# A change to a kernel

A Trainium2 kernel in raw Bass. Each change is traced through the code before it is run; then its result is given, and at the end why.

## The inputs

From the reference program:

~~~python
D_MODEL = 1024
BATCH = 1
SEQ = 256
DEPTH = 2
CHUNK = 64
EPS = 1e-6
GMLP_BLOCK = 128
A_HEADS = 4
A_WIDTH = D_MODEL // 2
A_HEAD_DIM = A_WIDTH // A_HEADS
POOL_WINDOWS = (2, 4, 8, 16)
B_GROUPS = len(POOL_WINDOWS)
B_WIDTH = D_MODEL // 2
B_GROUP_DIM = B_WIDTH // B_GROUPS
AB_IN_WIDTH = 2 * A_WIDTH + B_WIDTH
AB_OUT_WIDTH = A_WIDTH + B_WIDTH
RWKV_HEAD_DIM = 64
RWKV_HEADS = D_MODEL // RWKV_HEAD_DIM
DECAY_RANK = max(32, round(1.8 * D_MODEL ** 0.5 / 32) * 32)
AAA_RANK = max(32, round(1.8 * D_MODEL ** 0.5 / 32) * 32)
MV_RANK = max(32, round(1.3 * D_MODEL ** 0.5 / 32) * 32)
GATE_RANK = max(32, round(0.6 * D_MODEL ** 0.8 / 32) * 32)
GN_EPS = 64e-5
FFN_HIDDEN = ((8 * D_MODEL // 3 + 255) // 256) * 256
N_EVEN = (DEPTH + 1) // 2
N_ODD = DEPTH // 2
DEPTH_2 = 1
CONV_DIM = 1024
CONV_KERNEL = 31
N_HEADS = 8
QK_NOPE_DIM = 128
QK_ROPE_DIM = 64
V_HEAD_DIM = 128
Q_LORA_RANK = 384
KV_LORA_RANK = 256
ROPE_THETA = 10000.0
Q_BLOCK = 128
N_BRANCHES = 2
def setup_inputs(seed=0):
    out = dict(first_inputs(seed))
    for name, value in second_inputs(seed + 1).items():
        if name != "x":
            out[name + "_2"] = value
    return out
def setup_inputs(seed=0):
    import zlib
    import numpy as np
    out = dict(_drawn_inputs(seed))
    spreads = {}
    factors = {'ffn_norm': 2.889,
     'final_norm': 2.98,
     'sgu_gain': 6.13,
     'rwkv_w1': 8.0,
     'rwkv_w2': 8.0,
     'rwkv_a0': 3.2,
     'rwkv_a1': 3.386,
     'rwkv_a2': 3.439,
     'rwkv_k_k': 3.658,
     'rwkv_ln_w': 3.125,
     'rwkv_ln_b': 6.662,
     'b_ada_2': 3.875,
     'g_pre_mix_2': 7.677,
     'g_post_mix_2': 28.172,
     'g_pre_mlp_2': 24.687,
     'g_post_mlp_2': 30.048,
     'conv_b_2': 64.0,
     'conv_norm_g_2': 44.976,
     'conv_norm_b_2': 200.0,
     'q_norm_g_2': 8.0,
     'kv_norm_g_2': 8.0}
    for name, (base, spread) in spreads.items():
        noise = np.random.default_rng([zlib.crc32(name.encode()), seed]).standard_normal(out[name].shape)
        drawn = base * np.exp(spread * noise) if base else spread * noise
        out[name] = __import__('jax').numpy.asarray(drawn.astype(out[name].dtype))
    for name, factor in factors.items():
        out[name] = (out[name] * factor).astype(out[name].dtype)
    return out
~~~

## The kernel

This version passes the check below. Parts that the changes do not touch are left out, as marked.

~~~python
from contextlib import ExitStack
import numpy as np
import concourse.bass as bass
from concourse import mybir
F32 = mybir.dt.float32
F32R = mybir.dt.float32r
I32 = mybir.dt.int32
ACT = mybir.ActivationFunctionType
ALU = mybir.AluOpType
AX_X = mybir.AxisListType.X
P = 128
D = 1024
SEQ = 256
NT = SEQ // P
KT = D // P
# ... lines 16 to 18 left out
FC = 256
NFFN = FFN // FC
DFF = 4096
NMLP = DFF // FC
# ... lines 23 to 33 left out
SLOT = 2048
# ... lines 35 to 197 left out
def B(name):
    return BASE.get(name, 0)
IN_ORDER = (1, 2, 0)
OUT_ORDER = ((1, 1), (0, 1), (0, 0), (1, 0))
O_ORDER = ((0, 0), (1, 0), (0, 1), (1, 1))
class Plan:
    def __init__(self):
        self.uses, self.loads, self.next = [0, 0, 0], [0, 0, 0], 2
        self.order, self.at = [], {}
        self.spared = [0, 0, 0]
# ... lines 208 to 211 left out
        self.at[name] = (s, self.uses[s], self.loads[s], width)
# ... lines 213 to 216 left out
        self.at[name] = (list(self.uses), list(self.loads))
# ... lines 218 to 261 left out
def build(nc, A, masks_d, pool_d, out):
    plan = make_plan()
    ctx = ExitStack()
    with ctx:
# ... lines 266 to 268 left out
        def S(name):
            name = HOME.get(name, name)
            if name not in sems:
                sems[name] = ctx.enter_context(nc.semaphore(name.replace(".", "_")))
            return sems[name]
# ... lines 274 to 277 left out
        wh, wh_plain = rounded("wh", [P, 3, SLOT])
        wl, wl_plain = rounded("wl", [P, 3, SLOT])
        h = sb("h", [P, NT, D])
        xh = sb("xh", [P, KT, SEQ], F32R)
        xl, xl_plain = rounded("xl", [P, KT, SEQ])
        gh, gh_plain = rounded("gh", [P, 2, SEQ])
        gl, gl_plain = rounded("gl", [P, 2, SEQ])
# ... lines 285 to 290 left out
        def latent(part, kt):
            return ((lq_hi, lq_lo)[part] if kt < 3 else (gh, gl)[part])[:, kt % 3, :]
# ... lines 293 to 299 left out
        ps = ctx.enter_context(nc.psum_tensor("ps", [P, 8, 512], F32))
# ... lines 301 to 311 left out
        def mask_two(first, second):
            o, step = MI[first], MI[second] - MI[first]
# ... lines 314 to 329 left out
        ccol, unused, first = sm(8), sm(1), sm(1)
# ... lines 331 to 336 left out
        silu = W3(10, NT, 0, 512)
        hmid = W3(10, NT, 512, 512)
# ... lines 339 to 348 left out
        lo_ready = [S(f"lo_ready{i}") for i in range(3)]
        w_used = [S(f"w_used{i}") for i in range(3)]
        def f32(ap):
            return ap.bitcast(F32)
        def used(eng, name):
            s, use, _, _ = plan.at[name]
            eng.wait_ge(w_used[s], use + 1)
# ... lines 356 to 386 left out
        def _(sp):
            def load_block(name):
# ... lines 389 to 395 left out
                if use:
                    sp.wait_ge(lo_ready[s], use)
                for src, dst in sources(name):
                    sp.dma_start(dst, src).then_inc(raw_loaded[s], 16)
            def in_place(name):
                s, use, _, _ = plan.at[name]
                sp.wait_ge(w_used[s], use)
                sp.dma_start(wl_plain[:, s * SLOT:(s + 1) * SLOT].rearrange("p (a n) -> p a n", a=4), kblock(SRC["o"], name[1] * 512, 512, name[2]))\
                  .then_inc(raw_loaded[s], 16)
            def in_pieces(name, g):
                s, use, _, _ = plan.at[name]
                sp.wait_ge(w_used[s], use)
# ... lines 408 to 451 left out
            def load_ffn(l):
                uses, _ = plan.at[f"ffn{l}"]
                gate, up, down = A["ffn_w_gate"][l], A["ffn_w_up"][l], A["ffn_w_down"][l]
                def load_gu(c):
                    n0 = c * FC if isinstance(c, int) else sp.snap(c * FC)
                    for k in range(2):
                        dst = raw[:, k, :].rearrange("p (a n) -> p a n", a=4)
                        sp.wait_ge(lo_ready[k], uses[k] + c)
                        for j, w in enumerate((gate, up)):
                            sp.dma_start(dst[:, :, j * FC:(j + 1) * FC],
                                         w[k * 512:(k + 1) * 512, bass.ds(n0, FC)].rearrange("(a p) n -> p a n", p=P))\
                              .then_inc(raw_loaded[k], 16)
                def load_down(c, s, use):
                    r0 = c * FC if isinstance(c, int) else sp.snap(c * FC)
                    sp.wait_ge(lo_ready[s], uses[s] + use)
                    sp.dma_start(raw[:, s, :].rearrange("p (a n) -> p a n", a=2),
                                 down[bass.ds(r0, FC), :].rearrange("(a p) n -> p a n", p=P))\
# ... lines 469 to 481 left out
            def load_mlp():
                uses, _ = plan.at["mlp"]
                up, down = A["w_mlp_in_2"][0], A["w_mlp_out_2"][0]
                def load_up(s, c, use):
                    n0 = c * FC if isinstance(c, int) else sp.snap(c * FC)
                    sp.wait_ge(lo_ready[s], uses[s] + use)
                    sp.dma_start(raw[:, s, :].rearrange("p (a n) -> p a n", a=KT),
                                 up[:, bass.ds(n0, FC)].rearrange("(a p) n -> p a n", p=P)).then_inc(raw_loaded[s], 16)
                def load_down(c, s, use):
                    r0 = c * FC if isinstance(c, int) else sp.snap(c * FC)
                    sp.wait_ge(lo_ready[s], uses[s] + use)
                    sp.dma_start(raw[:, s, :].rearrange("p (a n) -> p a n", a=2),
                                 down[bass.ds(r0, FC), :].rearrange("(a p) n -> p a n", p=P)).then_inc(raw_loaded[s], 16)
                load_up(0, 0, 0)
                load_up(1, 1, 0)
                with sp.Fori(0, NMLP // 2 - 1) as i:
# ... lines 498 to 501 left out
                load_down(NMLP - 2, 2, NMLP - 2)
                load_down(NMLP - 1, 0, NMLP // 2)
# ... lines 504 to 514 left out
            for name in plan.order[4:]:
                if name in ("ffn0", "ffn1"):
                    load_ffn(int(name[3]))
                elif name == "mlp":
# ... lines 519 to 580 left out
        def _(pe):
            def mm3(o, lh, ll, rh, rl, start, stop):
                pe.matmul(o, lh, rh, start=start, stop=False)
                pe.matmul(o, ll, rh, start=False, stop=False)
                return pe.matmul(o, lh, rl, start=False, stop=stop)
# ... lines 586 to 590 left out
            def arrive(name):
                s, use, _, _ = plan.at[name]
                pe.wait_ge(lo_ready[s], use + 1)
                return s
            def half(s, kts, outs, n, start, stop, j0=0):
                for t in range(NT):
                    for j, kt in enumerate(kts):
                        w = slice((j0 + j) * n, (j0 + j + 1) * n)
                        m = mm3(outs[t], xh[:, kt, tok(t)], xl[:, kt, tok(t)], wh[:, s, w], wl[:, s, w],
                                start and j == 0, stop and j == len(kts) - 1)
                return m
            def quarter(s, kts, t, o, start, stop):
                for j, kt in enumerate(kts):
                    w = slice(j * 512, (j + 1) * 512)
                    m = mm3(o, xh[:, kt, tok(t)], xl[:, kt, tok(t)], wh[:, s, w], wl[:, s, w], start and j == 0, stop and j == len(kts) - 1)
                return m
            def linear(what, xname, n_chunks, xcount=0, n=512, free=None, after=None, by_tile=False, c0=0):
                for c in range(c0, n_chunks):
                    if free:
                        free(c)
                    o = [ps[:, 2 * t + c if by_tile else 2 * (c % 2) + t, 0:n] for t in range(NT)]
                    for k in range(2):
# ... lines 613 to 615 left out
                        half(s, range(4 * k, 4 * k + 4), o, n, k == 0, k == 1).then_inc(w_used[s], 1)
# ... lines 617 to 639 left out
            def hidden_transposes(name):
                for t in range(NT):
                    for j in range(2):
                        m = pe.transpose(ps[:, 6, j * SEQ + t * P:j * SEQ + (t + 1) * P], hmid[:, t, j * P:(j + 1) * P], ident)
                m.then_inc(S(name + ".mT"), 1)
            def down_part(s, j, first):
                for t in range(NT):
                    for n in range(2):
                        w = slice(j * D + n * 512, j * D + (n + 1) * 512)
                        m = mm3(ps[:, 2 * t + n, :], gh[:, j, tok(t)], gl[:, j, tok(t)], wh[:, s, w], wl[:, s, w], first and j == 0, False)
                return m
            def last_down(name):
                for t in range(NT):
                    for n in range(2):
                        for j in range(2):
                            w = slice(j * D + n * 512, j * D + (n + 1) * 512)
                            m = mm3(ps[:, 2 * t + n, :], xh[:, j, tok(t)], xl[:, j, tok(t)], wh[:, 0, w], wl[:, 0, w], False, j == 1)
                        if (t, n) == (NT - 1, 1):
                            m.then_inc(w_used[0], 1)
                        else:
                            m.then_inc(S(name + ".out"), 1)
            def ffn_loop(l, added):
                f = f"ffn{l}"
                uses, _ = plan.at[f]
                def gu_half(k, c, b):
                    pe.wait_ge(lo_ready[k], uses[k] + c + 1)
                    pe.wait_ge(lo_ready[k], uses[k] + 1)
                    m = half(k, range(4 * k, 4 * k + 4), [ps[:, b, :], ps[:, b + 1, :]], 512, k == 0, k == 1)
                    m.then_inc(w_used[k], 1)
                def body(i, first, before_last=False):
                    if not first:
                        pe.wait_ge(S(f + ".h"), B(f + ".h") + i + 1)
                    gu_half(0, i + 1, 4)
                    pe.wait_ge(S(f + ".h"), B(f + ".h") + i + 1)
                    pe.wait_ge(S(f + ".h"), B(f + ".h") + 1)
                    hidden_transposes(f)
                    gu_half(1, i + 1, 4)
                    pe.wait_ge(S(f + ".gl"), B(f + ".gl") + i + 1)
                    pe.wait_ge(lo_ready[2], uses[2] + i + 1)
                    pe.wait_ge(lo_ready[2], uses[2] + 1)
                    down_part(2, 0, first)
                    if before_last:
                        pe.wait_ge(S(f + ".h"), B(f + ".h") + i + 2)
                        hidden_transposes(f)
                    down_part(2, 1, first).then_inc(w_used[2], 1)
                pe.wait_ge(S(f + ".xl"), B(f + ".xl") + 4)
                pe.wait_ge(lo_ready[0], uses[0] + 1)
# ... lines 687 to 690 left out
                m.then_inc(w_used[0], 1)
                pe.wait_ge(S(f + ".xl"), B(f + ".xl") + 8)
                gu_half(1, 0, 0)
                body(0, True)
                with pe.Fori(1, NFFN - 2) as i:
                    body(i, False)
                body(NFFN - 2, False, True)
                pe.wait_ge(S(f + ".gl"), B(f + ".gl") + NFFN)
                pe.wait_ge(lo_ready[0], uses[0] + NFFN + 1)
                last_down(f)
            def mlp_loop():
                uses, _ = plan.at["mlp"]
                def up(s, use, t, kts=range(KT)):
                    if t == 0:
                        pe.wait_ge(lo_ready[s], uses[s] + use + 1)
                        pe.wait_ge(lo_ready[s], uses[s] + 1)
                    for kt in kts:
                        m = mm3(ps[:, 4 + s, t * FC:(t + 1) * FC], xh[:, kt, tok(t)], xl[:, kt, tok(t)],
                                wh[:, s, kt * FC:(kt + 1) * FC], wl[:, s, kt * FC:(kt + 1) * FC],
# ... lines 710 to 730 stand in the diff
                    up(1, 0, 0, range(0, 4))
                    pe.wait_ge(S("pre2.xl"), B("pre2.xl") + 4)
                    up(0, 0, 0, range(4, KT))
                    tile_transposes("pre2", 1)
                    up(1, 0, 0, range(4, KT))
                    spin(7, 6)
                    pe.wait_ge(S("pre2.xl"), B("pre2.xl") + 6)
                    up(0, 0, 1, range(0, 4))
                    pe.wait_ge(S("pre2.xl"), B("pre2.xl") + 8)
                    up(0, 0, 1, range(4, KT))
                    up(1, 0, 1, range(0, 4))
# ... lines 742 to 757 stand in the diff
            def turn(dst, src, nk=P):
                return pe.transpose(dst, src, masks[0:nk, 0:nk])
            pe.wait_ge(S("ones"), B("ones") + 1)
            for _ in range(12):
                pe.matmul(ps[:, 1, 0:P], ones[:, :], ones[:, :], start=True, stop=True)
            pe.wait_ge(S("masks"), B("masks") + 16)
            pe.wait_ge(S("rows"), B("rows") + 16 * 2)
            turn(ps[:, 0, 0:P], W(6, 0, P))
            turn(ps[:, 0, P:P + 5], W(6, P, P)[0:5, :], 5).then_inc(S("cols_T"), 1)
            pe.wait_ge(S("x_loaded"), B("x_loaded") + 16)
            raw_transposes("mix0", range(4))
            spin(1, 8)
            def late_columns():
                pe.wait_ge(S("conv_rows"), B("conv_rows") + 16)
                for kt in range(KT):
                    m = turn(ps[:, 4, kt * CK:(kt + 1) * CK], W(6, 256 + kt * P, P)[0:CK, :], CK)
# ... lines 774 to 779 left out
            def in_product(c, k):
                s = arrive(("ab_in", c, k))
                o = [ps[:, in_bank[c] + t, :] for t in range(NT)]
                half(s, range(4 * k, 4 * k + 4), o, 512, k == 0, k == 1).then_inc(w_used[s], 1)
            pe.wait_ge(S("cols"), B("cols") + 1)
            pe.wait_ge(S("mix0.xl"), B("mix0.xl") + 2)
            pe.wait_ge(S("in0.lo"), B("in0.lo") + 1)
# ... lines 787 to 790 left out
            half(s0, range(2, 4), o0, 512, False, False, 2).then_inc(w_used[s0], 1)
# ... lines 792 to 828 left out
            def out_product(c, k, tiles=range(NT)):
# ... lines 830 to 832 left out
                if tiles[-1] == NT - 1:
                    m.then_inc(w_used[s], 1)
# ... lines 835 to 859 left out
            for part, x in enumerate((hT, xx)):
                for t in range(NT):
# ... lines 862 to 867 left out
                    for kt in range(KT):
                        first, last = part == 0 and kt == 0, part == 1 and kt == KT - 1
                        pe.matmul(ps[:, 2 * t, 0:P], x[:, kt, tok(t)], rank_wa[part][:, kt, :], start=first, stop=last)
                        m = pe.matmul(ps[:, 2 * t + 1, 0:GRANK], x[:, kt, tok(t)], rank_g[part][:, kt, :], start=first, stop=last)
# ... lines 872 to 910 left out
            for n, what in enumerate("krv"):
# ... lines 912 to 916 left out
                linear(what, "rkv.xl", 2, xcount=8 * n, free=rkv_free, after=between[n])
# ... lines 918 to 1161 left out
            def o_part(c, k, t, js=range(4)):
                s = arrive(("o", c, k))
                for j in js:
                    kt, w = 4 * k + j, slice(j * 512, (j + 1) * 512)
                    m = mm3(ps[:, 2 * c + t, :], xh[:, kt, tok(t)], xl[:, kt, tok(t)], wh[:, s, w], wl[:, s, w],
                            kt == 0, kt == KT - 1)
                if t == NT - 1 and js[-1] == 3:
                    m.then_inc(w_used[s], 1)
# ... lines 1170 to 1209 left out
            def first_glu():
# ... lines 1211 to 1224 left out
                quarter(s0, range(0, 4), 1, o[1], True, False).then_inc(w_used[s0], 1)
                pe.wait_ge(S("pre.xl"), B("pre.xl") + 8)
                quarter(s1, range(4, 8), 1, o[1], False, True).then_inc(w_used[s1], 1)
# ... lines 1228 to 1242 left out
            linear("glu", "pre.xl", 4, c0=1, free=glu_free, after={(1, 0): turn_u(0), (1, 1): gate_rows, (2, 0): turn_u(1), (3, 0): turn_u(2)})
            for n, nw in ((0, QL), (1, KL + ROPE)):
                pe.wait_ge(S("glu"), B("glu") + 2 * (n + 3))
                o = [ps[:, 2 * (n % 2) + t, 0:nw] for t in range(NT)]
                for k in range(2):
                    s = arrive(("lat", n, k))
                    half(s, range(4 * k, 4 * k + 4), o, nw, k == 0, k == 1).then_inc(w_used[s], 1)
# ... lines 1250 to 1268 left out
            linear("gate", "pre.xl", 4, free=gate_free)
            pe.wait_ge(S("gatev"), B("gatev") + 6)
            pe.wait_ge(S("lq.xl"), B("lq.xl") + 3)
            for j in range(4):
                s = arrive(("uq", j))
                w4 = [x[:, s, 0:3 * 384].rearrange("p (k i c) -> p k i c", k=3, i=2) for x in (wh, wl)]
                if j >= 2:
                    pe.wait_ge(S("qn"), B("qn") + j - 1)
                for i in range(2):
                    for kt in range(3):
                        mm3(ps[:, j % 2, i * SEQ:(i + 1) * SEQ], w4[0][:, kt, i, 0:NOPE], w4[1][:, kt, i, 0:NOPE],
# ... lines 1280 to 1282 left out
                for t in range(NT):
                    for kt in range(3):
                        m = mm3(ps[:, 2 + t, j * P:(j + 1) * P], latent(0, kt)[:, tok(t)], latent(1, kt)[:, tok(t)],
                                w4[0][:, kt, :, NOPE:NOPE + ROPE], w4[1][:, kt, :, NOPE:NOPE + ROPE], kt == 0, kt == 2)
                m.then_inc(w_used[s], 1)
# ... lines 1288 to 1298 left out
            for j in range(2):
                s = arrive(("ukv", j))
                w4 = [x[:, s, :].rearrange("p (k i c) -> p k i c", k=2, i=4) for x in (wh, wl)]
# ... lines 1302 to 1307 left out
                for i in range(4):
                    for kt in range(2):
                        m = mm3(ps[:, bk + i // 2, (i % 2) * SEQ:(i % 2 + 1) * SEQ], w4[0][:, kt, i, 0:NOPE], w4[1][:, kt, i, 0:NOPE],
# ... lines 1311 to 1314 left out
                for t in range(NT):
                    for kt in range(2):
                        m = mm3(ps[:, bk + 2 + t, :], latent(0, 3 + kt)[:, tok(t)], latent(1, 3 + kt)[:, tok(t)],
                                w4[0][:, kt, :, NOPE:NOPE + VD], w4[1][:, kt, :, NOPE:NOPE + VD], kt == 0, kt == 1)
                m.then_inc(w_used[s], 1)
# ... lines 1320 to 1342 left out
            def conv_taps(i):
                batch = PE_TAPS[i * TAP_BATCH:(i + 1) * TAP_BATCH]
                pe.wait_ge(S("diag"), B("diag") + i * TAP_BATCH + len(batch))
                for d, (kt, k) in zip(diags[i % 2], batch):
# ... lines 1347 to 1385 left out
            for c in range(2):
# ... lines 1387 to 1393 left out
                half(s, range(2, 4), o, 512, False, False, 2).then_inc(w_used[s], 1)
# ... lines 1395 to 1399 left out
                half(s, range(4, 8), o, 512, False, True).then_inc(w_used[s], 1)
# ... lines 1401 to 1409 left out
            linear("conv_out", "cv.xl", 2, free=lambda c: pe.wait_ge(S("yb"), B("yb") + 2 * (c + 1)),
                   after={(1, 0): lambda: mixed_transposes((0, 1))})
            def out_part(c, k, t):
                s = arrive(("out", c, k))
                hi, lo = spare[c] if k else (wh[:, s, :], wl[:, s, :])
                for j in range(4):
                    kt, w = 4 * k + j, slice(j * 512, (j + 1) * 512)
                    m = mm3(ps[:, 2 * t + c, :], xh[:, kt, tok(t)], xl[:, kt, tok(t)], hi[:, w], lo[:, w], kt == 0, kt == KT - 1)
# ... lines 1418 to 1422 left out
            out_part(1, 0, 1).then_inc(w_used[plan.at["out", 1, 0][0]], 1)
# ... lines 1424 to 1426 left out
            out_part(0, 0, 1).then_inc(w_used[plan.at["out", 0, 0][0]], 1)
# ... lines 1428 to 1432 left out
        def _(act):
# ... lines 1434 to 1438 left out
            def split_hi(s, use, loaded, width=SLOT, spared=0):
                act.wait_ge(raw_loaded[s], loaded)
                if not isinstance(use, int) or use > 0:
                    act.wait_ge(w_used[s], use - spared)
                if not isinstance(use, int):
                    act.wait_ge(raw_loaded[s], 16)
                act.activation(wh[:, s, 0:width], raw[:, s, 0:width], ACT.Copy).then_inc(hi_ready[s], 1)
            def split(*names):
                for name in names:
                    s, use, loaded, width = plan.at[name]
                    split_hi(s, use, loaded, width)
# ... lines 1450 to 1487 left out
            def split_in_place(name):
                s, use, loaded, _ = plan.at[name]
                act.wait_ge(raw_loaded[s], loaded)
                act.wait_ge(w_used[s], use)
                act.activation(wh[:, s, :], wl_plain[:, s * SLOT:(s + 1) * SLOT], ACT.Copy).then_inc(hi_ready[s], 1)
# ... lines 1493 to 1499 left out
            def ffn_loop(f, uses, loads, per, fn, before_gh=None, after_gh=None, after_first=None):
                def gu(k, c):
                    split_hi(k, uses[k] + c, loads[k] + per[k] * c + per[k])
                def body(i, last):
                    if last:
                        split_hi(0, uses[0] + NFFN, loads[0] + per[0] * NFFN + per[2])
                    else:
                        gu(0, i + 1)
                    act.wait_ge(w_used[1], uses[1] + i + 1)
                    if not isinstance(i, int):
                        act.wait_ge(S(f + ".h"), B(f + ".h") + i)
                        act.wait_ge(S(f + ".h"), B(f + ".h") + 1)
                    elif i > 0:
                        act.wait_ge(S(f + ".h"), B(f + ".h") + i)
                    for t in range(NT):
                        act.activation(silu[:, t, :], ps[:, FFN_BANK(i) + t, 0:FC], fn, scale=nrs[f][:, t:t + 1]).then_inc(S(f + ".act"), 1)
                    if not last:
                        gu(1, i + 1)
                    elif before_gh:
                        before_gh()
                    act.wait_ge(S(f + ".mT"), B(f + ".mT") + i + 1)
                    if not last:
                        act.wait_ge(w_used[2], uses[2] + i)
                    act.wait_ge(S(f + ".mT"), B(f + ".mT") + 1)
                    act.activation((xh if last else gh)[:, 0:2, :], ps[:, 6, :].rearrange("p (a n) -> p a n", a=2), ACT.Copy).then_inc(S(f + ".gh"), 1)
                    if not last:
                        split_hi(2, uses[2] + i, loads[2] + per[2] * i + per[2])
                    elif after_gh:
                        after_gh()
                for n in range(3):
                    body(n, False)
                    if after_first:
                        after_first(n)
                with act.Fori(3, NFFN - 1) as i:
                    body(i, False)
                body(NFFN - 1, True)
            def mlp_loop():
                uses, loads = plan.at["mlp"]
# ... lines 1538 to 1574 stand in the diff
            act.dma_start(masks[:, MHEAD:NMASK], masks_d[:, MHEAD:NMASK]).then_inc(S("more_masks"), 16)
            act.wait_ge(S("ones"), B("ones") + 1)
            act.activation(first, ones[:, 0:1], ACT.Identity)
            act.wait_ge(S("cols"), B("cols") + 1)
            s0, _, loaded, _ = plan.at["ab_in", 1, 0]
            norm_hi("mix0", "mix_norm", 0, kps=(0,))
            act.wait_ge(raw_loaded[s0], loaded)
            act.activation(wh[:, s0, 0:D], raw[:, s0, 0:D], ACT.Copy).then_inc(S("in0.hi"), 1)
            norm_hi("mix0", "mix_norm", 0, kps=(1,))
            act.activation(wh[:, s0, D:2 * D], raw[:, s0, D:2 * D], ACT.Copy).then_inc(hi_ready[s0], 1)
            norm_hi("mix0", "mix_norm", 0, kps=(2, 3))
            split(("ab_in", 1, 1), ("ab_in", 2, 0))
            act.wait_ge(S("masks"), B("masks") + 16)
            norm_std("mix0", "x_loaded", 16)
            split(("ab_in", 2, 1))
            act.wait_ge(S("mix0.rs"), B("mix0.rs") + 1)
            za = W3(0, NT)
# ... lines 1592 to 1620 left out
            split_hi(0, u_[0], l_[0] + 32)
            split_hi(1, u_[1], l_[1] + 32)
# ... lines 1623 to 1836 left out
            split_hi(0, u_[0], l_[0] + 32)
# ... lines 1838 to 1840 left out
            split_hi(1, u_[1], l_[1] + 32)
# ... lines 1842 to 1849 left out
            def second_glu_block():
# ... lines 1851 to 1853 left out
                act.wait_ge(w_used[s], use)
                act.activation(wh[:, s, 0:1024], raw[:, s, 0:1024], ACT.Copy).then_inc(S("glu.half"), 1)
                act.activation(wh[:, s, 1024:SLOT], raw[:, s, 1024:SLOT], ACT.Copy).then_inc(hi_ready[s], 1)
# ... lines 1857 to 1961 left out
            def diag_taps(i):
# ... lines 1963 to 1965 left out
                for d, (kt, k) in zip(diags[i % 2], batch):
# ... lines 1967 to 2061 left out
            for n in range(2):
                split_hi(n, u_[n], l_[n] + 16, spared=plan.spared[n])
# ... lines 2064 to 2093 left out
            for t in range(NT):
                for c in range(2):
                    if (t, c) == (NT - 1, 1):
                        act.wait_ge(w_used[0], u_[0] + NMLP // 2 + 1)
# ... lines 2098 to 2107 left out
        def _(v):
# ... lines 2109 to 2113 left out
            def split_lo(s, use, width=SLOT):
                v.wait_ge(hi_ready[s], use + 1)
                if not isinstance(use, int):
                    v.wait_ge(hi_ready[s], 1)
                v.tensor_tensor(wl[:, s, 0:width], raw[:, s, 0:width], f32(wh[:, s, 0:width]), ALU.subtract).then_inc(lo_ready[s], 1)
            def split(*names):
                for name in names:
                    s, use, _, width = plan.at[name]
                    split_lo(s, use, width)
            def spare_lo(n):
                s, use, _, _ = plan.at["out", n, 1]
                v.wait_ge(hi_ready[s], use + 1)
                v.tensor_tensor(spare[n][1][:, :], raw[:, s, :], f32(spare[n][0][:, :]), ALU.subtract).then_inc(lo_ready[s], 1)
# ... lines 2127 to 2143 left out
            def norm_lo(name, gain, base, kps=range(4)):
                for kp in kps:
                    v.wait_ge(S(name + ".xh"), B(name + ".xh") + 2 * kp + 2)
                    for j in range(2):
                        kt = 2 * kp + j
                        v.scalar_tensor_tensor(out=xl[:, kt, :], in0=ps[:, 4 + kp, j * SEQ:(j + 1) * SEQ], scalar=col(gain, base + kt),
                                               in1=f32(xh[:, kt, :]), op0=ALU.mult, op1=ALU.subtract).then_inc(S(name + ".xl"), 1)
# ... lines 2151 to 2168 left out
            def modulated_lo(name, t, k):
                o, tk = slice(4 * k, 4 * k + 4), slice(t * P, (t + 1) * P)
                v.tensor_tensor(xl[:, o, tk], hT_of[name][:, o, tk], f32(xh[:, o, tk]), ALU.subtract).then_inc(S(name + ".xl"), 2)
            def copy_lo(name, banks, kps=range(4)):
                for kp, b in enumerate(banks):
# ... lines 2174 to 2177 left out
                    v.tensor_tensor(xl[:, o, :], ps[:, b, :].rearrange("p (a n) -> p a n", a=2), f32(xh[:, o, :]), ALU.subtract)\
                     .then_inc(S(name + ".xl"), 2)
            def down_done(f, uses, t, c):
                if (t, c) == (NT - 1, 1):
                    v.wait_ge(w_used[0], uses[0] + NFFN + 1)
# ... lines 2183 to 2205 left out
            def ffn_loop(f, uses, ride=(0, 0, 0, 0), before_gl=None):
                def body(i, last):
                    split_lo(0, uses[0] + i + 1)
                    if not (isinstance(i, int) and i == 0):
                        v.wait_ge(S(f + ".mT"), B(f + ".mT") + i)
                    for t in range(NT):
                        v.wait_ge(S(f + ".act"), B(f + ".act") + i * 2 + t + 1)
                        if not isinstance(i, int):
                            v.wait_ge(S(f + ".act"), B(f + ".act") + 1)
                        m = v.scalar_tensor_tensor(out=hmid[:, t, :], in0=ps[:, FFN_BANK(i) + t, FC:2 * FC], scalar=nrs[f][:, t:t + 1],
                                                   in1=silu[:, t, :], op0=ALU.mult, op1=ALU.mult)
                    m.then_inc(S(f + ".h"), 1)
                    if not last:
                        ada(ride[0])
                        split_lo(1, uses[1] + i + 1)
                        ada(ride[1])
                    elif before_gl:
                        before_gl()
                    v.wait_ge(S(f + ".gh"), B(f + ".gh") + i + 1)
                    if not isinstance(i, int):
                        v.wait_ge(S(f + ".gh"), B(f + ".gh") + 1)
                    hi, lo = (xh, xl) if last else (gh, gl)
                    v.tensor_tensor(lo[:, 0:2, :], ps[:, 6, :].rearrange("p (a n) -> p a n", a=2), f32(hi[:, 0:2, :]), ALU.subtract)\
                     .then_inc(S(f + ".gl"), 1)
                    if not last:
                        ada(ride[2])
                        split_lo(2, uses[2] + i)
                        ada(ride[3])
                body(0, False)
                if any(ride):
                    for i in range(1, NFFN - 1):
                        body(i, False)
                else:
                    with v.Fori(1, NFFN - 1) as i:
                        body(i, False)
# ... lines 2241 to 2277 stand in the diff
            s0 = plan.at["ab_in", 1, 0][0]
            norm_lo("mix0", "mix_norm", 0, kps=(0,))
            v.wait_ge(S("in0.hi"), B("in0.hi") + 1)
            v.tensor_tensor(wl[:, s0, 0:D], raw[:, s0, 0:D], f32(wh[:, s0, 0:D]), ALU.subtract).then_inc(S("in0.lo"), 1)
            norm_lo("mix0", "mix_norm", 0, kps=(1,))
            v.wait_ge(hi_ready[s0], 1)
            v.tensor_tensor(wl[:, s0, D:2 * D], raw[:, s0, D:2 * D], f32(wh[:, s0, D:2 * D]), ALU.subtract).then_inc(lo_ready[s0], 1)
            norm_lo("mix0", "mix_norm", 0, kps=(2, 3))
            split(("ab_in", 1, 1), ("ab_in", 2, 0))
            v.wait_ge(S("x_loaded"), B("x_loaded") + 16)
            row_scales("mix0")
            split(("ab_in", 2, 1))
            za = W3(0, NT)
            v.wait_ge(S("v_ready"), B("v_ready") + 2)
            for t in range(NT):
                m = mean_square(za[:, t, AW:D], AW, vss[:, t:t + 1], W(2, t * 512, 512))
            m.then_inc(S("v_ss"), 1)
# ... lines 2295 to 2310 left out
            for b in range(2):
                v.wait_ge(S("ab.yh"), B("ab.yh") + 2 * (b + 1))
                for j in range(2):
                    kt = 2 * b + j
                    v.scalar_tensor_tensor(out=xl[:, kt, :], in0=ps[:, 6 + b, j * SEQ:(j + 1) * SEQ], scalar=col("pool_scale", kt),
                                           in1=f32(xh[:, kt, :]), op0=ALU.mult, op1=ALU.subtract).then_inc(S("ab.xl"), 1)
# ... lines 2317 to 2325 left out
            for b in range(2):
                v.wait_ge(S("ab.xh"), B("ab.xh") + b + 1)
                o = slice(4 + 2 * b, 6 + 2 * b)
                v.tensor_tensor(xl[:, o, :], ps[:, 4 + b, :].rearrange("p (a n) -> p a n", a=2), f32(xh[:, o, :]), ALU.subtract)\
                 .then_inc(S("ab.xl"), 2)
            split(("ab_out", 1, 0))
            split_lo(0, plan.at["ffn0"][0][0])
            add_linear("ab_out", "mix0.add", 0, 0)
            split_lo(1, plan.at["ffn0"][0][1])
# ... lines 2335 to 2349 left out
            def difference(t):
# ... lines 2351 to 2355 left out
                v.tensor_tensor(xx[:, :, a:b], hT[:, :, a - 1:b - 1], hT[:, :, a:b], ALU.subtract).then_inc(S("mix1.xx"), 1)
# ... lines 2357 to 2373 left out
            def mix_lo(n, src, k):
                v.wait_ge(S("rkv.xh"), B("rkv.xh") + 2 * n + k + 1)
                o = slice(4 * k, 4 * k + 4)
                v.tensor_tensor(xl[:, o, :], src[:, o, :], f32(xh[:, o, :]), ALU.subtract).then_inc(S("rkv.xl"), 4)
# ... lines 2378 to 2429 left out
            for t in range(NT):
                for c in range(2):
# ... lines 2432 to 2435 left out
                    v.tensor_tensor(W(buf, 1024, 512), ps[:, 4 + n, :], sig[:, t, o], ALU.subtract).then_inc(S("cum_prev"), 1)
# ... lines 2437 to 2489 left out
            def one_more_than(src, ready, dst, done, free=None):
                def step(g):
                    v.wait_ge(S("wkv." + ready), B("wkv." + ready) + g + 1)
                    if free:
                        v.wait_ge(S("wkv." + free), B("wkv." + free) + g + 1)
# ... lines 2495 to 2515 left out
            def split_in_place(name, part):
# ... lines 2517 to 2519 left out
                m = v.tensor_tensor(wl[:, s, o], wl_plain[:, at:at + 1024], f32(wh[:, s, o]), ALU.subtract)
                if part:
                    m.then_inc(lo_ready[s], 1)
# ... lines 2523 to 2566 left out
            first, second, third = [("o",) + n for n in O_ORDER[:3]]
            for g in (0, 2):
# ... lines 2569 to 2584 left out
                if g == 0:
                    split_in_place(first, 0)
# ... lines 2587 to 2593 left out
                if g == 0:
                    split_in_place(first, 1)
# ... lines 2596 to 2627 left out
            split_lo(0, plan.at["ffn1"][0][0])
            norm_lo("ffn1", "ffn_norm", KT, kps=(0, 1))
            add_linear("o", "mix1.add", 1)
            split_lo(1, plan.at["ffn1"][0][1])
# ... lines 2632 to 2642 left out
            v.tensor_tensor(wl[:, s_glu, 0:1024], raw[:, s_glu, 0:1024], f32(wh[:, s_glu, 0:1024]), ALU.subtract)
# ... lines 2644 to 2663 left out
            v.tensor_tensor(wl[:, s_, 1024:SLOT], raw[:, s_, 1024:SLOT], f32(wh[:, s_, 1024:SLOT]), ALU.subtract).then_inc(lo_ready[s_], 1)
# ... lines 2665 to 2698 left out
            def angles():
# ... lines 2700 to 2708 left out
                link(v.tensor_scalar(turns, turns, 12582912.0, None, ALU.subtract))
# ... lines 2710 to 2748 left out
            for b in range(3):
                v.wait_ge(S("lq.xh"), B("lq.xh") + min(2 * b + 2, 5))
                for kt in range(2 * b, min(2 * b + 2, 5)):
                    v.scalar_tensor_tensor(out=latent(1, kt), in0=ps[:, 4 + b, (kt % 2) * SEQ:(kt % 2 + 1) * SEQ],
                                           scalar=col("q_norm_g_2", kt) if kt < 3 else col("kv_norm_g_2", kt - 3), in1=f32(latent(0, kt)),
                                           op0=ALU.mult, op1=ALU.subtract).then_inc(S("lq.xl"), 1)
# ... lines 2755 to 2793 left out
            def out_lo(i):
                v.wait_ge(S("at.xh"), B("at.xh") + i + 1)
                v.tensor_tensor(xl[:, i, :], ps[:, 4 + i % 2, 0:SEQ], f32(xh[:, i, :]), ALU.subtract).then_inc(S("at.xl"), 1)
# ... lines 2797 to 2841 left out
            for k in range(2):
                o = slice(4 * k, 4 * k + 4)
                v.tensor_tensor(cv[:, o, :], cv[:, o, :], cmean.unsqueeze(1).to_broadcast([P, 4, SEQ]), ALU.subtract).then_inc(S("cv_c"), 1)
# ... lines 2845 to 2864 left out
            for k in range(2):
                v.wait_ge(S("cv.xh"), B("cv.xh") + k + 1)
                o = slice(4 * k, 4 * k + 4)
                v.tensor_tensor(xl[:, o, :], cv[:, o, :], f32(xh[:, o, :]), ALU.subtract).then_inc(S("cv.xl"), 4)
# ... lines 2869 to 2929 left out
            for t in range(NT):
                for c in range(2):
                    if (t, c) == (NT - 1, 1):
                        v.wait_ge(w_used[0], u_[0] + NMLP // 2 + 1)
# ... lines 2934 to 3003 left out
        for both, n in zip(("xt0_mrb", "x_off", "gk_mrk", "x2_x2t"), pairs):
# ... lines 3005 to 3040 left out
~~~

## The check

Each version is built for the chip and then run in the instruction-level simulator with its race detector on. The run must end, and the outputs must be finite and agree with the reference within bounds. A version can fail by a data race, a semaphore race, a deadlock, NaN or inf, wrong values, a read of memory that it has not written, or a refusal by the build. The simulator fills memory that was never written with NaN and refuses most reads of bytes that still belong to an earlier tile. The race detector takes semaphore waits and drains, with what follows from them, as order. Queue order serves between TensorE's matmuls and transposes, except in the row-tile case below; on another engine it does not order a compute instruction's write after an earlier compute instruction's read, whatever the distance. It also counts as data races, when nothing orders them, two engines on one PSUM bank and 32-partition quadrant, reads included; two matmuls from different row tiles of one tiling mode into one bank and quadrant; and two Pool instructions in which different Q7 cores both read or both write the same 16 partitions, the cores being counted from each operand's start partition. A wait on an engine's compute instruction covers its earlier compute instructions. Most reads of SBUF or PSUM bytes last written under another tensor's name are refused, padding included.

## Change 1, to the kernel above

~~~diff
--- before.py
+++ after.py
@@ -710,21 +710,35 @@
                                 kt == 0, kt == KT - 1)
                     if t == NT - 1 and kts[-1] == KT - 1:
                         m.then_inc(w_used[s], 1)
-                def body(c, s_next, use_next, before_last=False):
-                    pe.wait_ge(S("mlp.act"), B("mlp.act") + c)
-                    up(s_next, use_next, 0)
-                    pe.wait_ge(S("mlp.h"), B("mlp.h") + c + 1)
-                    pe.wait_ge(S("mlp.h"), B("mlp.h") + 1)
-                    hidden_transposes("mlp")
-                    up(s_next, use_next, 1)
+                def up_turned(s, use, halves=range(2)):
+                    pe.wait_ge(lo_ready[s], uses[s] + use + 1)
+                    pe.wait_ge(lo_ready[s], uses[s] + 1)
+                    for j in halves:
+                        for kt in range(KT):
+                            w = slice(kt * FC + j * P, kt * FC + (j + 1) * P)
+                            m = mm3(ps[:, 4 + s, j * SEQ:(j + 1) * SEQ], wh[:, s, w], wl[:, s, w], xh[:, kt, :], xl[:, kt, :],
+                                    kt == 0, kt == KT - 1)
+                    if halves[-1] == 1:
+                        m.then_inc(w_used[s], 1)
+                def down(c, first=False):
                     pe.wait_ge(S("mlp.gl"), B("mlp.gl") + c + 1)
+                    pe.wait_ge(S("mlp.gl"), B("mlp.gl") + 1)
                     pe.wait_ge(lo_ready[2], uses[2] + c + 1)
                     pe.wait_ge(lo_ready[2], uses[2] + 1)
-                    down_part(2, 0, False)
-                    if before_last:
-                        pe.wait_ge(S("mlp.h"), B("mlp.h") + c + 2)
-                        hidden_transposes("mlp")
-                    down_part(2, 1, False).then_inc(w_used[2], 1)
+                    down_part(2, 0, first)
+                    down_part(2, 1, first).then_inc(w_used[2], 1)
+                def second_body():
+                    pe.wait_ge(S("mlp.act"), B("mlp.act") + 1)
+                    up_turned(0, 1, range(0, 1))
+                    pe.wait_ge(S("mlp.h"), B("mlp.h") + 2)
+                    hidden_transposes("mlp")
+                    up_turned(0, 1, range(1, 2))
+                    down(1)
+                def body(c, s_next, use_next):
+                    pe.wait_ge(S("mlp.h"), B("mlp.h") + c)
+                    pe.wait_ge(S("mlp.h"), B("mlp.h") + 1)
+                    up_turned(s_next, use_next)
+                    down(c)
                 def first_body():
                     pe.wait_ge(S("pre2.xl"), B("pre2.xl") + 2)
                     up(0, 0, 0, range(0, 4))
@@ -742,16 +756,13 @@
                     pe.wait_ge(S("mlp.h"), B("mlp.h") + 1)
                     hidden_transposes("mlp")
                     up(1, 0, 1, range(4, KT))
-                    pe.wait_ge(S("mlp.gl"), B("mlp.gl") + 1)
-                    pe.wait_ge(lo_ready[2], uses[2] + 1)
-                    down_part(2, 0, True)
-                    down_part(2, 1, True).then_inc(w_used[2], 1)
+                    down(0, True)
                 first_body()
+                second_body()
                 with pe.Fori(0, NMLP // 2 - 2) as i:
-                    body(i * 2 + 1, 0, i + 1)
                     body(i * 2 + 2, 1, i + 1)
-                body(NMLP - 3, 0, NMLP // 2 - 1)
-                body(NMLP - 2, 1, NMLP // 2 - 1, True)
+                    body(i * 2 + 3, 0, i + 2)
+                body(NMLP - 2, 1, NMLP // 2 - 1)
                 pe.wait_ge(S("mlp.gl"), B("mlp.gl") + NMLP)
                 pe.wait_ge(lo_ready[0], uses[0] + NMLP // 2 + 1)
                 last_down("mlp")
@@ -1538,37 +1549,42 @@
                 free = [n - m for n, m in zip(uses, plan.spared)]
                 def up(s, use):
                     split_hi(s, uses[s] + use, loads[s] + 16 * use + 16, spared=plan.spared[s])
-                def body(c, s, use, more):
-                    if isinstance(c, int) and c == 0:
+                def rows_body(c):
+                    if c == 0:
                         split_hi(2, uses[2], loads[2] + 16, spared=plan.spared[2])
-                    act.wait_ge(w_used[s], free[s] + use + 1)
-                    if not (isinstance(c, int) and c == 0):
+                    act.wait_ge(w_used[c], free[c] + 1)
+                    if c:
                         act.wait_ge(S("mlp.h"), B("mlp.h") + c)
-                        act.wait_ge(S("mlp.h"), B("mlp.h") + 1)
-                    act.activation(silu[:, :, :], ps[:, 4 + s, :].rearrange("p (t n) -> p t n", t=NT), ACT.Relu)\
+                    act.activation(silu[:, :, :], ps[:, 4 + c, :].rearrange("p (t n) -> p t n", t=NT), ACT.Relu)\
                        .then_inc(S("mlp.act"), 1)
-                    first = isinstance(c, int) and c == 0
-                    if more and not first:
+                    if c:
+                        up(1, 1)
+                        split_hi(2, uses[2] + 1, loads[2] + 32, spared=plan.spared[2])
+                    act.wait_ge(S("mlp.mT"), B("mlp.mT") + c + 1)
+                    act.wait_ge(w_used[2], free[2] + c)
+                    act.activation(gh[:, 0:2, :], ps[:, 6, :].rearrange("p (a n) -> p a n", a=2), ACT.Copy).then_inc(S("mlp.gh"), 1)
+                    if c == 0:
+                        up(0, 1)
+                def body(c, s, use):
+                    last = isinstance(c, int) and c == NMLP - 1
+                    if last:
+                        split_hi(0, uses[0] + NMLP // 2, loads[0] + 16 * (NMLP // 2) + 16)
+                    elif not isinstance(c, int):
                         up(s, use + 1)
-                    if isinstance(c, int) and c == NMLP - 1:
-                        split_hi(0, uses[0] + NMLP // 2, loads[0] + 16 * (NMLP // 2) + 16)
-                    elif not (isinstance(c, int) and c == 0):
-                        split_hi(2, uses[2] + c, loads[2] + 16 * c + 16, spared=plan.spared[2])
-                    act.wait_ge(S("mlp.mT"), B("mlp.mT") + c + 1)
-                    last = isinstance(c, int) and c == NMLP - 1
+                    act.wait_ge(S("mlp.h"), B("mlp.h") + c + 1)
+                    act.wait_ge(S("mlp.h"), B("mlp.h") + 1)
                     if not last:
                         act.wait_ge(w_used[2], free[2] + c)
-                    act.wait_ge(S("mlp.mT"), B("mlp.mT") + 1)
-                    act.activation((xh if last else gh)[:, 0:2, :], ps[:, 6, :].rearrange("p (a n) -> p a n", a=2), ACT.Copy).then_inc(S("mlp.gh"), 1)
-                    if first:
-                        up(s, use + 1)
-                body(0, 0, 0, True)
+                    act.activation((xh if last else gh)[:, 0:2, :], hmid[:, :, :], ACT.Copy).then_inc(S("mlp.gh"), 1)
+                    if not last:
+                        split_hi(2, uses[2] + c, loads[2] + 16 * c + 16, spared=plan.spared[2])
+                rows_body(0)
+                rows_body(1)
                 with act.Fori(0, NMLP // 2 - 2) as i:
-                    body(i * 2 + 1, 1, i, True)
-                    body(i * 2 + 2, 0, i + 1, True)
-                body(NMLP - 3, 1, NMLP // 2 - 2, True)
-                body(NMLP - 2, 0, NMLP // 2 - 1, False)
-                body(NMLP - 1, 1, NMLP // 2 - 1, False)
+                    body(i * 2 + 2, 0, i + 1)
+                    body(i * 2 + 3, 1, i + 1)
+                body(NMLP - 2, 0, NMLP // 2 - 1)
+                body(NMLP - 1, 1, NMLP // 2 - 1)
             act.dma_start(masks[:, 0:MHEAD], masks_d[:, 0:MHEAD]).then_inc(S("masks"), 16)
             act.dma_start(W(6, 0, P), A["vectors"][0:P, :]).then_inc(S("rows"), 16)
             act.dma_start(W(6, P, P)[0:CONVW - P, :], A["vectors"][P:CONVW, :]).then_inc(S("rows"), 16)
@@ -2241,37 +2257,46 @@
                 body(NFFN - 1, True)
             def mlp_loop():
                 uses, _ = plan.at["mlp"]
-                def body(c, s, use, more):
-                    if isinstance(c, int) and c == 0:
+                free = [n - m for n, m in zip(uses, plan.spared)]
+                def rows_body(c):
+                    if c == 0:
                         split_lo(2, uses[2])
                     else:
                         v.wait_ge(S("mlp.mT"), B("mlp.mT") + c)
                     v.wait_ge(S("mlp.act"), B("mlp.act") + c + 1)
-                    if not isinstance(c, int):
-                        v.wait_ge(S("mlp.act"), B("mlp.act") + 1)
                     v.tensor_tensor(hmid[:, :, :], silu[:, :, :], silu[:, :, :], ALU.mult).then_inc(S("mlp.h"), 1)
-                    first = isinstance(c, int) and c == 0
-                    if more and not first:
+                    if c:
+                        split_lo(1, uses[1] + 1)
+                        split_lo(2, uses[2] + 1)
+                    v.wait_ge(S("mlp.gh"), B("mlp.gh") + c + 1)
+                    v.tensor_tensor(gl[:, 0:2, :], ps[:, 6, :].rearrange("p (a n) -> p a n", a=2), f32(gh[:, 0:2, :]), ALU.subtract)\
+                     .then_inc(S("mlp.gl"), 1)
+                    if c == 0:
+                        split_lo(0, uses[0] + 1)
+                def body(c, s, use):
+                    last = isinstance(c, int) and c == NMLP - 1
+                    v.wait_ge(w_used[s], free[s] + use + 1)
+                    v.wait_ge(w_used[s], free[s] + 1)
+                    turned_up = ps[:, 4 + s, :].rearrange("p (a n) -> p a n", a=2)
+                    v.scalar_tensor_tensor(out=hmid[:, :, :], in0=turned_up, scalar=0.0, in1=turned_up, op0=ALU.max, op1=ALU.mult)\
+                     .then_inc(S("mlp.h"), 1)
+                    if last:
+                        split_lo(0, uses[0] + NMLP // 2)
+                    elif not isinstance(c, int):
                         split_lo(s, uses[s] + use + 1)
-                    if isinstance(c, int) and c == NMLP - 1:
-                        split_lo(0, uses[0] + NMLP // 2)
-                    elif not (isinstance(c, int) and c == 0):
+                    v.wait_ge(S("mlp.gh"), B("mlp.gh") + c + 1)
+                    v.wait_ge(S("mlp.gh"), B("mlp.gh") + 1)
+                    hi, lo = (xh, xl) if last else (gh, gl)
+                    v.tensor_tensor(lo[:, 0:2, :], hmid[:, :, :], f32(hi[:, 0:2, :]), ALU.subtract).then_inc(S("mlp.gl"), 1)
+                    if not last:
                         split_lo(2, uses[2] + c)
-                    v.wait_ge(S("mlp.gh"), B("mlp.gh") + c + 1)
-                    if not isinstance(c, int):
-                        v.wait_ge(S("mlp.gh"), B("mlp.gh") + 1)
-                    hi, lo = (xh, xl) if isinstance(c, int) and c == NMLP - 1 else (gh, gl)
-                    v.tensor_tensor(lo[:, 0:2, :], ps[:, 6, :].rearrange("p (a n) -> p a n", a=2), f32(hi[:, 0:2, :]), ALU.subtract)\
-                     .then_inc(S("mlp.gl"), 1)
-                    if first:
-                        split_lo(s, uses[s] + use + 1)
-                body(0, 0, 0, True)
+                rows_body(0)
+                rows_body(1)
                 with v.Fori(0, NMLP // 2 - 2) as i:
-                    body(i * 2 + 1, 1, i, True)
-                    body(i * 2 + 2, 0, i + 1, True)
-                body(NMLP - 3, 1, NMLP // 2 - 2, True)
-                body(NMLP - 2, 0, NMLP // 2 - 1, False)
-                body(NMLP - 1, 1, NMLP // 2 - 1, False)
+                    body(i * 2 + 2, 0, i + 1)
+                    body(i * 2 + 3, 1, i + 1)
+                body(NMLP - 2, 0, NMLP // 2 - 1)
+                body(NMLP - 1, 1, NMLP // 2 - 1)
             v.wait_ge(S("cols_T"), B("cols_T") + 1)
             v.tensor_copy(cols[:, 0:CONVW], ps[:, 0, 0:CONVW]).then_inc(S("cols"), 1)
             v.wait_ge(S("cols"), B("cols") + 1)
~~~

### Trace

1. The diff, in order.
- PE: `body` is replaced by `up_turned` (bank 4+s, weights as the stationary operand), `down`, `second_body` and a shorter `body`. These touch `mlp.h`, `mlp.act`, `mlp.gl`, `lo_ready` and `w_used`.
- PE `first_body`: its tail becomes `down(0, True)`.
- PE driver: `second_body()`, a loop over c = 2..13, then `body(NMLP - 2, ...)`.
- ACT: `rows_body(0)` and `rows_body(1)` keep Relu and bank 6. The new `body` copies `hmid` to `gh` or `xh`.
- V: the same two row bodies. The new `body` reads bank 4+s, writes `hmid`, then reads `hmid` to form `gl` or `xl`.

2. Chunk counting. NMLP = 4096/256 = 16. `first_body` computes up chunks 0 and 1 and down 0. `second_body` computes up 2 (`up_turned(0, 1)`), the transposes of chunk 1 and down 1. `Fori(0, 6)` gives c = 2 (up 3, slot 1, use 1) and c = 3 (up 4, slot 0, use 2), and at i = 5 it gives c = 12 and 13 (up 13 and 14). `body(14, 1, 7)` does up 15 and down 14, and `last_down` takes chunk 15. Slot 0 is released 8 times plus once in `last_down`, slot 1 8 times, slot 2 15 times. These match the earlier totals.

3. Shapes of `up_turned`. `wh[:, s, kt*256 + j*128 : +128]` is [128,128] and `xh[:, kt, :]` is [128,256], so the output is 128 partitions by 256 columns. Half j lands in columns j*256 to j*256+255 of one 2 KiB bank, which is the `[P, 2, SEQ]` form of `gh`. Starting half 1 clears the bank's written bits, but half 0 is already complete and its data stays. The interleaved transposes in `second_body` go to bank 6. This closes.

4. Is bank 4+s free when PE rewrites it? Up 2 writes bank 4 after `mlp.act` >= 1, the Relu of chunk 0. Up 3 waits `mlp.h` >= 2, which V raises only after the Relu of chunk 1. Up c+1 then waits `mlp.h` >= c, the V read of chunk c-1. V reads bank 4+s after `w_used[s]` >= `free[s] + use + 1`, the end of both halves, while PE's next up goes to the other bank. No bank conflict is found.

5. Can the split order deadlock? ACT makes chunk 2 in `rows_body(0)`, chunk 3 in `rows_body(1)`, and chunk c+2 in each symbolic body, ending at 15 for c = 13. V matches each. At c = 15 both split slot 0 for the last down. Slot 2's split of chunk c waits for down c-1, whose own waits are for `gl` of c-1 and the earlier split. At c = 2, V needs up 2, PE needs the lo split from the end of V's `rows_body(0)`, and ACT needs `mlp.h` 3. No cycle appears.

6. `gh` and `gl` reuse. ACT writes `gh` for chunk c after `w_used[2]` >= `free[2] + c`, so down c-1 is finished, and that down waited `mlp.gl` >= c, so V's read of old `gh` is finished too. V writes `gl` after `mlp.gh` >= c+1, which inherits this. For c = 15, ACT writes `xh` after `mlp.h` 16, itself after up 15. Closed.

7. Operands of the new V instruction: `in0=turned_up` and `in1=turned_up`, both `ps[:, 4 + s, :]`. The Trainium skill (PSUM — Partial Sum Buffer) says a VectorE instruction may take at most one tensor input from PSUM; given two, the second reads as zeros with no error. The product max(x,0)*x would then be zero for chunks 2 to 15, a wrong-value fault if modelled. Whether the builder refuses it is not printed. The previous form had both inputs in `silu`, in SBUF.

8. `hmid` reuse. The old code read `hmid` only with PE transposes, and V waited `mlp.mT` >= c before rewriting it. The new symbolic body has no `mlp.mT` wait, and `hmid` has two new readers, ACT's copy and V's subtract. ACT's read is covered: V waited `mlp.gh` >= c for chunk c-1 before the next write.

9. Is V's own read of `hmid` covered before V's next write? Take c = 2 then c = 3. V at c = 2 issues `v.tensor_tensor(lo[:, 0:2, :], hmid[:, :, :], ...)`, raising `mlp.gl` to 3. It then does `split_lo(2, uses[2] + 2)`, waiting `hi_ready[2]`. At c = 3 it waits `w_used[1]` >= `free[1] + 2`, the end of up 3, and writes `hmid[:, :, :]`. For an order, one of those waits must descend from `mlp.gl` 3 or a later V increment.

10. Test `w_used[1]`. PE `body(2, 1, 1)` waits `mlp.h` >= 2, runs up 3 and raises `w_used[1]`, and only then enters `down(2)`, where `mlp.gl` >= 3 is waited. Before up 3, PE's last `gl` wait was `down(1)`, `mlp.gl` >= 2. So this increment does not follow V's read of chunk 2.

11. Test `hi_ready[2]`. ACT's split for chunk 2 waits its DMA, which waits `lo_ready[2]` from the split of chunk 1, and waits `w_used[2]` for down 1. It follows ACT's own `gh` copy. None of these follows `mlp.gl` 3. V's intervening `split_lo` gives no order either: its `lo_ready[2]` is waited by PE in `down(2)`, after up 3.

12. Middle trip, c = 8 after c = 7: the wait is for up 8, raised in PE `body(7)` before `down(7)` waits `mlp.gl` >= 8. Last trip, c = 15 after 14: up 15 is raised in `body(14)` before `mlp.gl` >= 15. The gap recurs at every step from c = 3 to 15. The check states that queue order on an engine other than TensorE does not order a write after an earlier read, whatever the distance. A split lying between them therefore does not help.

13. Is V's read after its own write covered? ACT's copy waits `mlp.h` >= c+1 and V waits `mlp.gh` >= c+1, so yes. The first turned body also closes: V writes `hmid` at c = 2 after up 2's second half, which PE issued after the transposes of chunk 1.

14. `mlp.act` and `mlp.mT` now end 2 above their bases where they ended 16 above. Whether a later name shares them through `HOME` and `BASE` is in lines left out, so nothing is concluded.

15. Weighing. The unordered write of `hmid` after V's own subtract holds on every schedule and is met at chunk 3. The double PSUM operand in step 7 would give finite wrong values at the end, or a refusal that the printed lines do not show. The forecast is a data race on `hmid`, with wrong values from the doubled PSUM input as the second candidate.

Verdict before the run: it fails with a data race (chance of passing: 15 in 100).

### Result

The version was refused by the build.

~~~text
AssertionError: scalar_tensor_tensor: in0 and in1 cannot both be in PSUM; an instruction reads at most one non-scalar input from PSUM (copy one to SBUF first)
  line 2123, in build: @block.vector
  line 2954, in _: mlp_loop()
  line 2296, in mlp_loop: body(i * 2 + 2, 0, i + 1)
  line 2281, in body: v.scalar_tensor_tensor(out=hmid[:, :, :], in0=turned_up, scalar=0.0, in1=turned_up, op0=ALU.max, op1=ALU.mult)\
~~~

## Trying a fix

Step 7 found it: the refused line 2281 gives `turned_up`, in bank 4+s, as both `in0` and `in1`, reached from the loop body at line 2296. ACT's Relu into `silu` supplies SBUF inputs. Steps 9 to 12 need an own `mlp.gl` wait before `hmid` is rewritten.

~~~diff
--- before.py
+++ after.py
@@ -1568,4 +1568,10 @@
                 def body(c, s, use):
                     last = isinstance(c, int) and c == NMLP - 1
+                    act.wait_ge(w_used[s], free[s] + use + 1)
+                    act.wait_ge(w_used[s], free[s] + 1)
+                    act.wait_ge(S("mlp.h"), B("mlp.h") + c)
+                    act.wait_ge(S("mlp.h"), B("mlp.h") + 1)
+                    act.activation(silu[:, :, :], ps[:, 4 + s, :].rearrange("p (a n) -> p a n", a=2), ACT.Relu)\
+                       .then_inc(S("mlp.act"), 1)
                     if last:
                         split_hi(0, uses[0] + NMLP // 2, loads[0] + 16 * (NMLP // 2) + 16)
@@ -2258,5 +2264,4 @@
             def mlp_loop():
                 uses, _ = plan.at["mlp"]
-                free = [n - m for n, m in zip(uses, plan.spared)]
                 def rows_body(c):
                     if c == 0:
@@ -2276,9 +2281,9 @@
                 def body(c, s, use):
                     last = isinstance(c, int) and c == NMLP - 1
-                    v.wait_ge(w_used[s], free[s] + use + 1)
-                    v.wait_ge(w_used[s], free[s] + 1)
-                    turned_up = ps[:, 4 + s, :].rearrange("p (a n) -> p a n", a=2)
-                    v.scalar_tensor_tensor(out=hmid[:, :, :], in0=turned_up, scalar=0.0, in1=turned_up, op0=ALU.max, op1=ALU.mult)\
-                     .then_inc(S("mlp.h"), 1)
+                    v.wait_ge(S("mlp.act"), B("mlp.act") + c + 1)
+                    v.wait_ge(S("mlp.act"), B("mlp.act") + 1)
+                    v.wait_ge(S("mlp.gl"), B("mlp.gl") + c)
+                    v.wait_ge(S("mlp.gl"), B("mlp.gl") + 1)
+                    v.tensor_tensor(hmid[:, :, :], silu[:, :, :], silu[:, :, :], ALU.mult).then_inc(S("mlp.h"), 1)
                     if last:
                         split_lo(0, uses[0] + NMLP // 2)
~~~

Both inputs of the square are now in SBUF, and `mlp.act` again rises 16 times. ACT's Relu follows the end of its up and V's read of the last `silu`; `mlp.gl` >= c orders the subtract before the next `hmid` write. No wait closes a cycle. The main risk is `mlp.mT`, which now rises 2 times where left-out bases may expect 16; a smaller one is the later reuse of bank 6. Chance of passing: 77 in 100.

The patched version passed the check.

The run confirms the three hunks together; it was not run on a chip, and no run tested the `mlp.gl` wait alone. The patch cures both faults and keeps the turned products without transposes from chunk 2 on. It gives up the one-instruction square: ACT again reads the bank and fills `silu`. PE's kept `mlp.h` wait now orders more than needed, since `mlp.act` marks the bank's last read. The forecast's `mlp.mT` risk guessed at left-out lines; no failure came of it.

## Why change 1 failed

The deciding rule is the operand limit that the message states and the Trainium skill (PSUM — Partial Sum Buffer) gives for VectorE: one non-scalar input from PSUM. Naming the same bytes twice gives no exemption. Before the change, ACT's Relu was the only reader of the bank and Vector multiplied `silu` by itself, in SBUF; `rows_body` still does so, which is why the build got past it.

On a chip. The build refuses this version, so no program exists and nothing reaches a chip.

The trace in hindsight. Step 7 found the operands and cited the right rule, then left the matter at "Whether the builder refuses it is not printed". Step 15 ranked it below a race. The rule was a fixed operand limit, both operands were printed as slices of `ps`, and the check lists a refusal by the build among the ways to fail. Such a refusal comes before any simulation, so it should have led the ranking over any race, including one certain on every schedule.

The race of steps 9 to 12 was traced from the printed waits. No run shows it, since the build stopped first. The patched version does not have it, because Vector waits `mlp.gl` >= c before it writes `hmid`.

To carry over. When a change makes a Vector instruction read PSUM directly, as by folding an activation and a multiply into one, count its non-scalar PSUM inputs, the same slice named twice being two. Rank a broken operand limit as a likely build refusal, ahead of any race that only a run could show.
